# A change to a kernel

A Trainium2 kernel in raw Bass. Each change is traced through the code before it is run; then its result is given, and at the end why.

## The inputs

From the reference program:

~~~python
D_MODEL = 1024
BATCH = 1
SEQ = 1024
DEPTH = 1
HEAD_DIM = 64
N_HEADS = D_MODEL // HEAD_DIM
N_SB_HEADS = N_HEADS // 2
N_DSA_HEADS = N_HEADS - N_SB_HEADS
SB_WIDTH = N_SB_HEADS * HEAD_DIM
DSA_WIDTH = N_DSA_HEADS * HEAD_DIM
MIX_WIDTH = SB_WIDTH + DSA_WIDTH
KV_LORA = D_MODEL // 4
N_IDX_HEADS = 4
IDX_DIM = 64
TOPK_MAX = 256
Q_BLOCK = 128
D_FF = -(-8 * D_MODEL // (3 * 256)) * 256
RMS_EPS = 1e-6
IN_SIZES = (SB_WIDTH, SB_WIDTH, SB_WIDTH,
            DSA_WIDTH, KV_LORA,
            N_IDX_HEADS * IDX_DIM, IDX_DIM,
            N_IDX_HEADS)
IN_COLS = sum(IN_SIZES)
kernel_name = "hybrid_stickbreak_dsa_adaln_block"
_drawn_inputs = setup_inputs
def setup_inputs(seed: int = 0) -> dict:
    key = jax.random.key(seed)
    ks = jax.random.split(key, 20)
    nrm = lambda k, shape, s: jax.random.normal(k, shape, jnp.float32) * s
    gain = lambda k, shape: 1.0 + nrm(k, shape, 0.02)
    L, D = DEPTH, D_MODEL
    return {
        "x": nrm(ks[0], (BATCH, SEQ, D), 1.0),
        "c": nrm(ks[1], (BATCH, D), 1.0),
        "w_mod": nrm(ks[2], (L, D, 6 * D), 0.5 * D ** -0.5),
        "b_mod": nrm(ks[3], (L, 6 * D), 0.02),
        "norm1_gain": gain(ks[4], (L, D)),
        "norm2_gain": gain(ks[5], (L, D)),
        "w_in": nrm(ks[6], (L, D, IN_COLS), D ** -0.5),
        "kv_gain": gain(ks[7], (L, KV_LORA)),
        "w_uk": nrm(ks[8], (L, KV_LORA, HEAD_DIM), KV_LORA ** -0.5),
        "w_uv": nrm(ks[9], (L, KV_LORA, HEAD_DIM), KV_LORA ** -0.5),
        "sb_out_gain": gain(ks[10], (L, SB_WIDTH)),
        "dsa_out_gain": gain(ks[11], (L, DSA_WIDTH)),
        "w_o": nrm(ks[12], (L, MIX_WIDTH, D), MIX_WIDTH ** -0.5),
        "w_gate": nrm(ks[13], (L, D, D_FF), D ** -0.5),
        "w_up": nrm(ks[14], (L, D, D_FF), D ** -0.5),
        "w_down": nrm(ks[15], (L, D_FF, D), D_FF ** -0.5),
        "w_mod_final": nrm(ks[16], (D, 2 * D), 0.5 * D ** -0.5),
        "b_mod_final": nrm(ks[17], (2 * D,), 0.02),
        "final_gain": gain(ks[18], (D,)),
    }
def setup_inputs(seed=0):
    import zlib
    import numpy as np
    out = dict(_drawn_inputs(seed))
    spreads = {}
    factors = {'norm2_gain': 8.0,
     'kv_gain': 8.0,
     'sb_out_gain': 23.408,
     'dsa_out_gain': 24.233,
     'final_gain': 8.796,
     'b_mod_final': 2.94}
    for name, (base, spread) in spreads.items():
        noise = np.random.default_rng([zlib.crc32(name.encode()), seed]).standard_normal(out[name].shape)
        drawn = base * np.exp(spread * noise) if base else spread * noise
        out[name] = __import__('jax').numpy.asarray(drawn.astype(out[name].dtype))
    for name, factor in factors.items():
        out[name] = (out[name] * factor).astype(out[name].dtype)
    return out
~~~

## The kernel

This version passes the check below. Parts that the changes do not touch are left out, as marked.

~~~python
from contextlib import ExitStack
import concourse.bass as bass
from concourse import mybir
F32 = mybir.dt.float32
F32R = mybir.dt.float32r
I32 = mybir.dt.int32
ALU = mybir.AluOpType
ACT = mybir.ActivationFunctionType
AX = mybir.AxisListType
P = 128
SEQ = 1024
D = 1024
NT = SEQ // P
KD = D // P
HD = 64
NH = 8
NPAIR = NH // 2
KV = D // 4
NIH = 4
# ... lines 20 to 24 left out
HALF = SEQ // 2
# ... lines 26 to 29 left out
IKW = HD + NIH
R_BMOD, R_N1, R_N2, R_KV, R_SBG, R_DG, R_C = 0, 48, 56, 64, 66, 70, 74
NROWS = R_C + KD
def soff(i):
    return P * (i * (i + 1) // 2)
class Kit:
    def __init__(self, nc):
        self.nc, self.used = nc, []
    def sem(self, name):
        self.used.append(self.nc.alloc_semaphore(name=name))
        return self.used[-1]
# ... lines 41 to 44 left out
    def sems(self, name, n):
        return [self.sem(f"{name}{i}") for i in range(n)]
def sbuf(nc, ctx, name, shape, dt=F32):
    return ctx.enter_context(nc.sbuf_tensor(name, shape, dt))
def psum(nc, ctx, name, shape, dt=F32):
    return ctx.enter_context(nc.psum_tensor(name, shape, dt))
def phase0(nc, k, g, A):
    with ExitStack() as ctx:
        xt = sbuf(nc, ctx, "xt", [P, NT, D])
        wm = sbuf(nc, ctx, "wm", [P, 2, KD, 512])
        acc = sbuf(nc, ctx, "mod_acc", [P, 4, 512])
# ... lines 56 to 67 left out
        wm_loaded = k.sems("wm_loaded", 2)
# ... lines 69 to 75 left out
        accd = k.sem("mod_acc_done")
# ... lines 77 to 81 left out
        rs = k.sem("rstd1_ready")
# ... lines 83 to 217 left out
def tile_products(pe, ps, wh, wl, xh, xl, halves=2):
    for t in range(KD):
        for w, x in ((wh, xh), (wh, xl), (wl, xh)):
            for f in range(halves):
                s = slice(HALF * f, HALF * f + HALF)
                last = pe.matmul(ps[:, s], w[:, t, :], x[:, t, s], start=(t == 0 and w is wh and x is xh),
                                 stop=(t == KD - 1 and w is wl))
    return last
def phase1(nc, k, g, A, scr):
    with ExitStack() as ctx:
# ... lines 228 to 288 left out
        kdh = k.sem("kd_hi_ready")
        kdl = k.sem("kd_lo_ready")
# ... lines 291 to 297 left out
        units = [(i, h) for i in range(2, NT) for h in range(NIH)]
        base_spill = (128, 64)
        width = lambda n: IKW if n == T_IKW else P
        with nc.Block() as block:
# ... lines 302 to 349 left out
            def _(act):
# ... lines 351 to 401 left out
                for i in range(NT):
                    act.activation(rl[:, 0, P * i:P * i + P], ps_s[:, 1, P * i:P * i + P], ACT.Copy,
                                   scale=g.rkv[:, i:i + 1]).then_inc(kvt, 1)
# ... lines 405 to 476 left out
            def _(pe):
# ... lines 478 to 486 left out
                for i in range(NT):
                    last = pe.transpose(ps_s[:, 0, NIH * i:NIH * i + NIH], evf[HD:IKW, 0, P * i:P * i + P],
                                        g.ident[HD:IKW, HD:IKW])
                last.then_inc(wtr, 1)
# ... lines 491 to 494 left out
                for u, (i, h) in enumerate(units):
# ... lines 496 to 498 left out
                    for c in range(0, w, HALF):
# ... lines 500 to 502 left out
                        last = pe.matmul(ps_s[:, u % 2, s], q, kil[:, s], start=False, stop=True)
                    last.then_inc(zs, 1)
                project(0, T_LAT + 1)
                pe.wait_ge(sqr, 2)
                pe.wait_ge(rel, len(units))
                for i in range(NT):
                    for t in range(2):
                        last = pe.matmul(ps_s[:, 0, i:i + 1], rl[:, t, P * i:P * i + P], g.ones[:, 0:1],
                                         start=(t == 0), stop=(t == 1))
                last.then_inc(ssm, 1)
                pe.wait_ge(kvl, 1)
                pe.wait_ge(lo, T_LAT + 2)
                for i in range(NT):
                    for t in range(2):
                        for x, w in ((lath, wkh), (lath, wkl), (latl, wkh)):
                            last = pe.matmul(ps_s[:, 1, P * i:P * i + P], x[:, t, P * i:P * i + P], w[:, t],
                                             start=(t == 0 and x is lath and w is wkh), stop=(t == 1 and x is latl))
                last.then_inc(kvp, 1)
                pe.wait_ge(kvt, NT)
                for i in range(NT):
                    last = pe.transpose(ps_s[:, 0, P * i:P * i + P], rl[:, 0, P * i:P * i + P], g.ident[:])
                last.then_inc(ktr, 1)
# ... lines 525 to 528 left out
            def _(dve):
                for u, (i, h) in enumerate(units):
                    w = P * (i + 1)
                    s = g.score[:, soff(i):soff(i + 1)]
                    dve.wait_ge(rel, u + 1)
                    if h == 0:
                        dve.tensor_scalar(s, rl[:, u % 2, 0:w], g.wtok[:, i, 0:1], None, ALU.mult).then_inc(scd, 1)
                    else:
                        dve.wait_ge(scd, u)
                        dve.scalar_tensor_tensor(out=s, in0=rl[:, u % 2, 0:w], scalar=g.wtok[:, i, h:h + 1], in1=s,
                                                 op0=ALU.mult, op1=ALU.add).then_inc(scd, 1)
                dve.memset(bit[:], 1 << 30).then_inc(tk, 1)
                dve.wait_ge(dgm, NT)
                def counts(at, done):
                    for i in range(2, NT):
                        w = slice(soff(i), soff(i + 1))
                        last = dve.tensor_scalar(junk[:, w], g.score[:, w], at(i - 2), None, ALU.is_ge, ALU.add,
                                                 accum_out=cnt[:, i - 2:i - 1])
                    last.then_inc(done, 1)
# ... lines 548 to 551 left out
                dve.tensor_scalar(key[:, b], cnt[:, b], float(TOPK), -2.0 ** 31, ALU.is_lt, ALU.mult).then_inc(tk, 1)
                with dve.Fori(0, 31) as n:
# ... lines 554 to 563 left out
                    dve.tensor_scalar(keep[:, b], cnt[:, b], float(TOPK), -1.0, ALU.is_ge, ALU.mult).then_inc(tk, 1)
# ... lines 565 to 576 left out
                def then(ins):
                    ins.then_inc(sl, 1)
                    done[0] += 1
                    dve.wait_ge(sl, done[0])
                for i in range(2, NT):
                    w = P * (i + 1)
                    s = g.score[:, soff(i):soff(i + 1)]
                    t = thr[:, i - 2:i - 1].bitcast(F32)
                    o = slice(i - 2, i - 1)
                    dve.tensor_scalar(gt[:, 0:w], s, t, None, ALU.is_gt, ALU.add, accum_out=cnt[:, o])
                    then(dve.tensor_scalar(eq[:, 0:w], s, t, None, ALU.is_equal))
                    dve.tensor_scalar(need[:, o], cnt[:, o], -1.0, float(TOPK), ALU.mult, ALU.add)
                    then(dve.tensor_tensor_scan(cum[:, 0:w], eq[:, 0:w], eq[:, 0:w], 0.0, ALU.add, ALU.max))
                    then(dve.scalar_tensor_tensor(out=eq[:, 0:w], in0=cum[:, 0:w], scalar=need[:, o],
                                                  in1=eq[:, 0:w], op0=ALU.is_le, op1=ALU.mult))
                    then(dve.tensor_tensor(gt[:, 0:w], gt[:, 0:w], eq[:, 0:w], ALU.add))
                    then(dve.tensor_scalar(gt[:, 0:w], gt[:, 0:w], -1.0, BIG, ALU.add, ALU.mult))
                    then(dve.tensor_tensor(s, gt[:, 0:w], g.dist[:, SEQ - w:SEQ], ALU.add))
def phase2(nc, k, g, scr):
    GRP = [[(G, b) for b in range(4 * G + 3, -1, -1)] for G in range(2)]
    HU = sum(len(x) for x in GRP)
    NU = 2 * HU
    units = [(j, G, b) for j in range(2) for grp in GRP for G, b in grp]
# ... lines 600 to 606 left out
    diag = [b >= 4 * G for j, G, b in units]
    ZS = 5
    with ExitStack() as ctx:
# ... lines 610 to 621 left out
        tmp = sbuf(nc, ctx, "o_lo_part", [HD, 2, HALF])
# ... lines 623 to 625 left out
        loaded = k.sems("sb_loaded", 2)
# ... lines 627 to 630 left out
        ex = k.sem("z_exp")
# ... lines 632 to 639 left out
        vd = k.sem("o_added")
# ... lines 641 to 644 left out
        def sl(u):
            j, G, b = units[u]
            return slice(off(G, b), HALF)
        def psl(u):
            j, G, b = units[u]
            return slice(first[G, b] + off(G, b), first[G, b] + HALF)
        def group_end(u):
            return units[u][2] == 0
        with nc.Block() as block:
            @block.sync
            def _(sp):
                scr2 = scr.rearrange("t x p n -> (t x p) n")
                def load(i, ahead, j):
                    for dst, t0, parts in ((qh, 0, (0, 0)), (ql, 0, (1, 1)), (ks, 4, (0, 1)), (vt, 8, (0, 1))):
                        for x in range(2):
                            d = dst[HD * x:HD * x + HD, j]
                            r = (2 * t0 + ahead + parts[x]) * P + HD * j
                            src = scr2[r:r + HD, :] if i is None else scr2[bass.ds(i * P + r, HD), :]
                            sp.dma_start(d if dst is vt else d.bitcast(F32), src).then_inc(loaded[j], 16)
                load(None, 0, 0)
                load(None, 0, 1)
                with sp.Fori(0, NH - 2, 2) as i:
                    for j in range(2):
                        sp.wait_ge(vd, i * HU + (HU * (j + 1) + 2))
                        load(i, 2, j)
            @block.scalar
            def _(act):
                act.sem_inc(ar, ZS)
                act.preload_act_table_set("natural_log_exp_and_others")
                with act.Fori(0, NH // 2) as it:
                    def step(s):
                        if s in (0, HU):
                            j = s // HU
                            for x in range(2):
                                act.wait_ge(v_tr, it * 4 + (2 * j + x + 1))
                                act.activation(vs[:, j, 4 * x:4 * x + 4, :], tv[:].rearrange("p (b d) -> p b d", b=4),
                                               ACT.Copy).then_inc(v_rdy, 1)
                        u = s
                        if at(u):
                            act.wait_ge(cl, it * NU + (u + 1))
                            act.activation(e[:, u % 2, sl(u)], e[:, u % 2, sl(u)], ACT.Exp).then_inc(ex, 1)
# ... lines 686 to 691 left out
                        if at(u):
                            act.wait_ge(ex, it * NU + (u + 1))
                            act.activation(e[:, u % 2, sl(u)], e[:, u % 2, sl(u)], ACT.Ln, bias=1.0).then_inc(ln, 1)
                        u = s - 6
                        if at(u) and group_end(u):
                            q = sum(group_end(x) for x in range(u))
                            act.wait_ge(vd, it * NU + (u + 3))
                            act.wait_ge(od, it * 4 + (q + 1))
                            act.activation(tmp[:, q % 2], o[HD:P, q % 2], ACT.Copy).then_inc(tm, 1)
# ... lines 701 to 703 left out
            def _(pool):
                pool.sem_inc(plr, 2)
                pool.sem_inc(alr, 2)
                with pool.Fori(0, NH // 2) as it:
                    for s in range(NU + 4):
                        u = s - 4
                        if at(u):
                            pool.wait_ge(ahr, it * NU + (u + 1))
                            pool.wait_ge(vd, it * NU + (u + 1))
# ... lines 713 to 720 left out
            def _(dve):
                dve.sem_inc(mx, 2)
                dve.sem_inc(od, 2)
                with dve.Fori(0, NH // 2) as it:
                    for s in range(-1, NU + 7):
                        u = s - 4
                        if at(u):
                            dve.wait_ge(ar, it * NU + (u + 1 + ZS))
                            dve.wait_ge(vd, it * NU + (u + 1))
# ... lines 730 to 745 left out
                        if at(u) and group_end(u):
                            q = sum(group_end(x) for x in range(u))
                            j, G, b = units[u]
                            dve.wait_ge(tm, it * 4 + (q + 1))
                            dve.tensor_tensor(g.osb[HD * j:HD * j + HD, bass.ds(it, 1), HALF * G:HALF * G + HALF]
                                              .rearrange("p a n -> p (a n)"), o[0:HD, q % 2], tmp[:, q % 2],
                                              ALU.add).then_inc(od, 1)
            @block.tensor
            def _(pe):
                pe.sem_inc(v_rdy, 1)
                pe.sem_inc(cum, 5)
                pe.sem_inc(vd, 2)
                with pe.Fori(0, NH // 2) as it:
                    for s in range(-1, NU + 5):
                        if s in (-1, HU - 1):
                            j = (s + 1) // HU
                            pe.wait_ge(loaded[j], it * 128 + 128)
                            for x in range(2):
                                pe.wait_ge(v_rdy, it * 4 + (2 * j + x + 1))
                                for b in range(4):
                                    last = pe.transpose(tv[:, P * b:P * b + P],
                                                        vt[:, j, P * (4 * x + b):P * (4 * x + b) + P], g.ident[:])
                                last.then_inc(v_tr, 1)
                        u = s + 1
                        if at(u):
                            j, G, b = units[u]
# ... lines 772 to 775 left out
                            last = pe.matmul(z[:, u % ZS, sl(u)], kb, ql[:, j, q], start=False, stop=True)
                            if diag[u]:
                                d = slice(off(G, b), off(G, b) + P)
                                last = pe.matmul(z[:, u % ZS, d], g.bigid[:], g.tneg[:], start=False, stop=True,
                                                 skip_group_check=True)
                            last.then_inc(z_rdy, 1)
                        u = s - 2
                        if at(u):
                            j, G, b = units[u]
                            pe.wait_ge(plr, it * NU + (u + 3))
                            for c in range(4 * G + 3, b - 1, -1):
                                w = g.tneg if c == b else g.nneg
                                s_ = slice(off(G, c), HALF)
                                for part in (ph, pl):
                                    last = pe.matmul(z[:, u % ZS, s_], w[:], part[:, first[G, c] + off(G, c):first[G, c] + HALF],
                                                     start=False, stop=(c == b and part is pl), skip_group_check=True)
                            last.then_inc(cum, 1)
                        u = s - 5
                        if at(u):
                            j, G, b = units[u]
                            q = sum(group_end(x) for x in range(u))
                            pe.wait_ge(alr, it * NU + (u + 3))
                            if b == 4 * G + 3:
                                pe.wait_ge(od, it * 4 + (q + 1))
                                pe.wait_ge(v_rdy, it * 4 + (2 * j + 3))
                            for part in (ah, al):
                                last = pe.matmul(o[:, q % 2, sl(u)], vs[:, j, b], part[:, u % 2, sl(u)],
                                                 start=(b == 4 * G + 3 and part is ah), stop=(b == 0 and part is al),
                                                 skip_group_check=True)
                            last.then_inc(vd, 1)
def phase3(nc, k, g, A, scr, vecs):
    chunks = []
    units = []
    for j in range(2):
        for i in range(NT - 1, -1, -1):
            for c in range(0, i + 1, 4):
                chunks.append((len(units), j, i, c, min(4, i + 1 - c)))
# ... lines 813 to 819 stand in the diff
        pe_ = sbuf(nc, ctx, "probs", [P, 2, SEQ])
        th = sbuf(nc, ctx, "pT_hi", [P, TS, HALF], F32R)
# ... lines 822 to 831 stand in the diff
        mb = sbuf(nc, ctx, "mb2", [P, 16])
        z = psum(nc, ctx, "ps_dz", [P, 2, SEQ])
        tr = psum(nc, ctx, "ps_dt", [P, 2, HALF])
        o = psum(nc, ctx, "ps_do", [P, 2, HALF])
        loaded = k.sems("d_loaded", 2)
        zr = k.sem("dz_ready")
        nsr = k.sem("d_slope_ready")
        seen = k.sem("dz_seen")
        tt = k.sem("neg_logits_ready")
        ex = k.sem("probs_ready")
        td = k.sem("p_transposed")
        thr = k.sem("pT_hi_ready")
        tlr = k.sem("pT_lo_ready")
        vd = k.sem("d_o_added")
# ... lines 846 to 857 stand in the diff
        rowd = k.sem("row_ready")
        row_stored = k.sem("row_stored")
        mods = [(A["w_mod"][0], 2 * D + 512 * c) for c in range(8)] + [(A["w_mod_final"], 512 * c) for c in range(4)]
# ... lines 861 to 866 stand in the diff
            @block.sync
            def _(sp):
                scr2 = scr.rearrange("t x p n -> (t x p) n")
                def load(i, row, j):
                    for x in range(2):
                        r = (12 * 2 + x) * P + HD * j + row
                        src = scr2[r:r + HD, :] if i is None else scr2[bass.ds(i * 2 * P + r, HD), :]
                        sp.dma_start(qs[HD * x:HD * x + HD, j].bitcast(F32), src).then_inc(loaded[j], 16)
                for j in range(2):
                    load(None, 0, j)
                def load_mod(c):
                    if c >= 2:
                        sp.wait_ge(accd, c - 1)
                    w, col = mods[c]
                    sp.dma_start(wm[:, c % 2], w.rearrange("(t p) n -> p t n", p=P)[:, :, col:col + 512])\
                      .then_inc(wm_loaded[c % 2], 16)
                for r, b in enumerate((A["b_mod"][0:1, 2 * D:3 * D], A["b_mod"][0:1, 5 * D:6 * D],
# ... lines 884 to 900 stand in the diff
                        n = 7 * c + t - 1
                        if n >= 2:
                            pool.wait_ge(summed, n - 1)
                        pool.tensor_scalar(prod[:, n % 2], wm[:, c % 2, t], g.csil[:, t:t + 1], None, ALU.mult)\
                            .then_inc(pr, 1)
                        pool.wait_ge(pr, n + 1)
                        if t == 1:
                            pool.wait_ge(chain, c + 1)
                        else:
                            pool.wait_ge(summed, n)
                        ins = pool.tensor_tensor(acc[:, c], acc[:, c], prod[:, n % 2], ALU.add)
                        ins.then_inc(summed, 1)
                    pool.wait_ge(summed, 7 * c + 7)
                    pool.sem_inc(accd, 1)
            @block.scalar
# ... lines 916 to 927 stand in the diff
                            act.wait_ge(tt, it * NU + (s + 3))
# ... lines 929 to 943 stand in the diff
                dve.sem_inc(tlr, 2)
                dve.sem_inc(oo, 2)
                with dve.Fori(0, NH // 2) as it:
                    for j in range(2):
# ... lines 948 to 983 stand in the diff
                dve.tensor_copy(g.b2[:], mb[:, 0:8]).then_inc(mbs, 1)
                dve.scalar_tensor_tensor(out=g.a2[:], in0=mb[:, 8:16], scalar=1.0, in1=g.cols[:, R_N2:R_N2 + 8],
                                         op0=ALU.add, op1=ALU.mult).then_inc(mbs, 1)
                dve.wait_ge(row_loaded, 16 * 5)
                for n, (c, r, half, ps) in enumerate(rows):
                    x = slice(HALF * half, HALF * half + HALF)
                    dve.wait_ge(rowm, n + 1)
                    dve.tensor_tensor(row[:, r, x], ps, row[:, r, x], ALU.add).then_inc(rowd, 1)
                dve.wait_ge(rowd, len(rows))
                for half in range(2):
                    x = slice(HALF * half, HALF * half + HALF)
                    dve.scalar_tensor_tensor(out=row[:, 3, x], in0=row[:, 3, x], scalar=1.0, in1=row[:, 4, x],
                                             op0=ALU.add, op1=ALU.mult).then_inc(rowd, 1)
            @block.tensor
            def _(pe):
# ... lines 999 to 1026 stand in the diff
                            pe.wait_ge(ex, it * NU + (u + 3))
                            pe.wait_ge(tlr, it * NC + (q + 1))
                            for b in range(m):
# ... lines 1030 to 1038 stand in the diff
                pe.wait_ge(accd, 6)
                for n in range(16):
# ... lines 1041 to 1047 stand in the diff
                    pe.matmul(ps, g.ones[:, 0:1], acc[:, c], start=True, stop=True).then_inc(rowm, 1)
def phase4(nc, k, g, A, vecs):
    NF = 2 * KD
    with ExitStack() as ctx:
        wl = sbuf(nc, ctx, "wo_lo", [P, KD, D], F32R)
        wh = sbuf(nc, ctx, "wo_hi", [P, KD, D], F32R)
        oh = sbuf(nc, ctx, "oT_hi", [P, KD, SEQ], F32R)
        ol = sbuf(nc, ctx, "oT_lo", [P, KD, SEQ], F32R)
        g1 = sbuf(nc, ctx, "gate1", [P, D])
        sq = sbuf(nc, ctx, "o_sq", [P, 2, HALF])
        hf = sbuf(nc, ctx, "o_full", [P, 2, HALF])
        rb = sbuf(nc, ctx, "sb_rstd", [P, HALF])
        s4 = sbuf(nc, ctx, "sb_ss", [P, 4 * NT])
        rc = sbuf(nc, ctx, "sb_rstd_col", [P, NT])
        ss = sbuf(nc, ctx, "d_ss", [P, NT])
        ps_s = psum(nc, ctx, "ps_ss", [P, 2, HALF])
        ps_t = psum(nc, ctx, "ps_ot", [P, 2, HALF])
        ps_y = psum(nc, ctx, "ps_y", [P, 4, HALF])
        x_loaded = k.sems("x1_loaded", NT)
        wo_loaded = k.sems("wo_loaded", KD)
# ... lines 1068 to 1093 left out
        with nc.Block() as block:
# ... lines 1095 to 1103 left out
            def _(act):
# ... lines 1105 to 1109 left out
                for i in range(NT):
                    if i >= 2:
                        act.wait_ge(dss, i - 1)
                    act.activation(hf[:, i % 2], g.otok[:, i], ACT.Square, accum_out=ss[:, i:i + 1]).then_inc(dss, 1)
                for n in range(4):
                    square_sb(n)
                for i in range(NT):
                    act.wait_ge(drs, 1)
                    act.activation(g.otok[:, i], g.otok[:, i], ACT.Copy, scale=ss[:, i:i + 1]).then_inc(dsc, 1)
                    if i >= 4:
                        square_sb(i)
                for h in range(2):
                    for f in range(4):
# ... lines 1123 to 1126 left out
                        act.activation(hf[:, n % 2], ps_t[:, f % 2], ACT.Copy,
                                       scale=g.cols[:, R_DG + f:R_DG + f + 1]).then_inc(hfd, 1)
                    for t in range(4 * h, 4 * h + 4):
                        act.wait_ge(wo_loaded[t], 16)
                        act.activation(wh[:, t], g.x1[:, t], ACT.Copy).then_inc(whr, 1)
                for i in range(NT):
# ... lines 1133 to 1135 left out
                    act.activation(g.otok[:, 0:2], g.x1[:, i].rearrange("p (a n) -> p a n", a=2), ACT.Square,
                                   accum_out=g.ss2[:, i:i + 1]).then_inc(s2, 1)
            @block.gpsimd
            def _(pool):
                pool.wait_ge(dss, NT)
                pool.tensor_scalar(ss[:], ss[:], 1.0 / (NH * HD), EPS, ALU.mult, ALU.add).then_inc(dsn, 1)
# ... lines 1142 to 1144 left out
                pool.tensor_tensor(rc[:], rc[:], g.nhalf[:], ALU.pow).then_inc(srs, 1)
# ... lines 1146 to 1150 left out
            def _(pe):
# ... lines 1152 to 1165 left out
                def transposes(h):
                    pe.wait_ge(dsc, 4 * h + 4)
                    for f in range(4):
# ... lines 1169 to 1171 left out
                        for b in range(4):
                            m = pe.transpose(ps_t[:, f % 2, P * b:P * b + P], g.otok[:, 4 * h + b, P * f:P * f + P],
# ... lines 1174 to 1183 left out
                for i in range(NT):
                    pe.wait_ge(olr, KD * (i // 4) + KD)
                    b = slice(P * i, P * i + P)
                    for c in range(2):
# ... lines 1188 to 1190 left out
                        for t in range(KD):
                            for x, w in ((oh, wh), (oh, wl), (ol, wh)):
                                m = pe.matmul(ps_y[:, n % 4], x[:, t, b], w[:, t, half(c)],
                                              start=(t == 0 and x is oh and w is wh), stop=(t == KD - 1 and x is ol))
                        m.then_inc(ym, 1)
            @block.vector
            def _(dve):
# ... lines 1198 to 1206 left out
                for n in range(3):
                    dve.wait_ge(ssr, n + 1)
                    dve.tensor_tensor(s4[:, 0:NT], s4[:, 0:NT], s4[:, NT * (n + 1):NT * (n + 2)], ALU.add).then_inc(ssr, 1)
                dve.wait_ge(ssr, 4)
                dve.tensor_scalar(rc[:], s4[:, 0:NT], 1.0 / (NH * HD), EPS, ALU.mult, ALU.add).then_inc(svr, 1)
                for h in range(2):
                    dve.wait_ge(srs, 1)
                    for b in range(4):
# ... lines 1215 to 1217 left out
                        dve.tensor_scalar(sq[:, b % 2, 0:P], g.ident[:], rc[:, n:n + 1], None, ALU.mult).then_inc(dgr, 1)
# ... lines 1219 to 1224 left out
                    for f in range(NPAIR):
# ... lines 1226 to 1228 left out
                        dve.scalar_tensor_tensor(out=hf[:, n % 2], in0=g.osb[:, f, half(h)],
                                                 scalar=g.cols[:, R_SBG + f:R_SBG + f + 1], in1=rb[:],
                                                 op0=ALU.mult, op1=ALU.mult).then_inc(hfr, 1)
# ... lines 1232 to 1237 left out
                for i in range(NT):
                    dve.wait_ge(x_loaded[i], 16)
                    for c in range(2):
# ... lines 1241 to 1246 left out
                        dve.tensor_tensor(hf[:, n % 2], ps_y[:, n % 4], g1[:, half(c)], ALU.mult).then_inc(yg, 1)
                        dve.wait_ge(yg, n + 1)
                        dve.tensor_tensor(g.x1[:, i, half(c)], g.x1[:, i, half(c)], hf[:, n % 2], ALU.add)\
                           .then_inc(x1r, 1)
def phase5(nc, k, g, A, vecs, out):
# ... lines 1252 to 1255 left out
    with ExitStack() as ctx:
# ... lines 1257 to 1281 left out
        wr_loaded = k.sems("wgu_loaded", MC)
        dr_loaded = k.sem("wd_loaded")
        ssn = k.sem("ss2_scaled")
        rs = k.sem("rstd2_ready")
# ... lines 1286 to 1301 left out
        add = k.sem("down_added")
# ... lines 1303 to 1312 left out
        with nc.Block() as block:
            @block.sync
            def _(sp):
                w = [A[n][0].rearrange("(t p) n -> p t n", p=P) for n in ("w_gate", "w_up")]
                wd = A["w_down"][0]
                def load_gu(it, m):
                    for j in range(2):
                        x = w[j][:, :, P * m:P * m + P] if it is None else w[j][:, :, bass.ds(it * (MC * P) + P * m, P)]
                        sp.dma_start(wr[:, m, j], x).then_inc(wr_loaded[m], 16)
                def load_d(it):
                    x = wd[0:MC * P, :] if it is None else wd[bass.ds(it * (MC * P), MC * P), :]
# ... lines 1324 to 1342 left out
            def _(act):
                act.wait_ge(rs, 1)
                for h in range(2):
                    for b in range(4):
# ... lines 1347 to 1349 left out
                        act.activation(xh[:, b], g.x1[:, i], ACT.Copy, scale=rstd[:, i:i + 1]).then_inc(xhr, 1)
                    for t in range(KD):
# ... lines 1352 to 1355 left out
                        act.activation(sg[:, n % 2], ps_d[:, n % 4], ACT.Identity, bias=g.b2[:, t:t + 1],
                                       scale=g.a2[:, t:t + 1]).then_inc(hfr, 1)
                with act.Fori(0, NCH) as it:
                    for m in range(MC):
                        act.wait_ge(wr_loaded[m], it * 32 + 32)
                        act.wait_ge(gu, it * UN + (2 * m + 2))
                        act.activation(wh[:, m], wr[:, m], ACT.Copy).then_inc(whr, 1)
                    for u in range(UN):
# ... lines 1364 to 1366 left out
                        if u == 0:
                            act.wait_ge(dsc, it + 1)
                            act.wait_ge(dm, it * ND + ND)
                            act.activation(dh[:], dr[:], ACT.Copy).then_inc(dhr, 1)
                for i in range(NT):
                    act.wait_ge(add, (NCH - 1) * ND + 2 * i + 2 + 4)
# ... lines 1373 to 1377 left out
            def _(pool):
                pool.sem_inc(wlr, MC)
                pool.sem_inc(dlr, 1)
                pool.tensor_scalar(ssv[:], g.ss2[:], 1.0 / D, EPS, ALU.mult, ALU.add).then_inc(ssn, 1)
                pool.wait_ge(ssn, 1)
                pool.tensor_tensor(rstd[:], ssv[:], g.nhalf[:], ALU.pow).then_inc(rs, 1)
# ... lines 1384 to 1400 left out
            def _(pe):
# ... lines 1402 to 1412 left out
                with pe.Fori(0, NCH) as it:
                    for m in range(MC):
                        pe.wait_ge(wlr, it * MC + (m + 1 + MC))
                        for h in range(2):
                            u = 2 * m + h
                            pe.wait_ge(gat, it * UN + (u + 1))
                            for j, ps in ((0, ps_g), (1, ps_u)):
                                for t in range(KD):
                                    for w, x in ((wh, hh), (wh, hl), (wl, hh)):
                                        last = pe.matmul(ps[:, u % 2], w[:, m, j, t], x[:, t, half(h)],
# ... lines 1423 to 1426 left out
                    for n in range(ND):
# ... lines 1428 to 1431 left out
                        for m in range(MC):
                            for x, w in ((ah, dh), (ah, dl), (al, dh)):
                                last = pe.matmul(ps_d[:, n % 4], x[:, m, P * i:P * i + P], w[:, m, half(c)],
# ... lines 1435 to 1437 left out
            def _(dve):
# ... lines 1439 to 1449 left out
                with dve.Fori(0, NCH) as it:
                    dve.wait_ge(dr_loaded, it * 16 + 16)
                    for m in range(MC):
                        ins = dve.tensor_tensor(dr[:, m], dr[:, m], g2[:], ALU.mult)
# ... lines 1454 to 1481 left out
def emit(nc, A, out, upto=9):
    with ExitStack() as ctx:
# ... lines 1484 to 1491 left out
        g.csil = sbuf(nc, ctx, "csil", [P, KD])
# ... lines 1493 to 1495 left out
        with ExitStack() as co:
            with ExitStack() as c03:
# ... lines 1498 to 1522 left out
                g.otok = co.enter_context(nc.sbuf_tensor("o_dtok", [P, NT, NH * HD], F32, side="right"))
# ... lines 1524 to 1552 left out
~~~

## The check

Each version is built for the chip and then run in the instruction-level simulator with its race detector on. The run must end, and the outputs must be finite and agree with the reference within bounds. A version can fail by a data race, a semaphore race, a deadlock, NaN or inf, wrong values, a read of memory that it has not written, or a refusal by the build. The simulator fills memory that was never written with NaN and refuses most reads of bytes that still belong to an earlier tile.

## Change 1, to the kernel above

~~~diff
--- before.py
+++ after.py
@@ -813,7 +813,7 @@
             units.append((j, i))
     NU, NC = len(units), len(chunks)
     last_chunk = [max(q for q in range(NC) if chunks[q][0] == u) for u in range(NU)]
-    TS = 3
+    TS = 4
     with ExitStack() as ctx:
         qs = sbuf(nc, ctx, "d_q_stack", [P, 2, SEQ], F32R)
         nl = sbuf(nc, ctx, "neg_logits", [P, 2, SEQ])
@@ -822,10 +822,10 @@
         tl = sbuf(nc, ctx, "pT_lo", [P, TS, HALF], F32R)
         nm = sbuf(nc, ctx, "neg_max", [P, 2])
         sm = sbuf(nc, ctx, "prob_sum", [P, 4])
-        rs = sbuf(nc, ctx, "prob_rsum", [P, 2])
+        rs = sbuf(nc, ctx, "prob_rsum", [P, 4])
         ns = sbuf(nc, ctx, "head_nslope", [P, 2])
         tmp = sbuf(nc, ctx, "od_lo_part", [P, 2, HD])
-        wm = sbuf(nc, ctx, "wmod_b", [P, 2, KD, 512])
+        wm = sbuf(nc, ctx, "wmod_b", [P, 3, KD, 512])
         acc = sbuf(nc, ctx, "mod_acc_b", [P, 12, 512])
         prod = sbuf(nc, ctx, "mod_prod", [P, 2, 512])
         row = sbuf(nc, ctx, "mod_rows", [1, 5, D])
@@ -846,12 +846,14 @@
         rc = k.sem("d_rsum_ready")
         f1 = k.sem("d_lo_out")
         oo = k.sem("d_o_stored")
-        wm_loaded = k.sems("wmb_loaded", 2)
+        wm_loaded = k.sems("wmb_loaded", 3)
         row_loaded = k.sem("row_bias_loaded")
         chain = k.sem("modb_first_product")
         pr = k.sem("modb_product")
         summed = k.sem("modb_summed")
         accd = k.sem("modb_acc_done")
+        accv = k.sem("modb_acc_done_dve")
+        accp = k.sem("modb_acc_step_dve")
         colm = k.sem("mod2_summed")
         rowm = k.sem("row_summed")
         mbs = k.sem("mod2_biased")
@@ -861,6 +863,7 @@
         rows = [(0, 0, 0, tr[0:1, 0]), (1, 0, 1, tr[0:1, 1]), (6, 1, 0, z[0:1, 0, HALF:]), (7, 1, 1, z[0:1, 1, 0:HALF]),
                 (8, 2, 0, z[0:1, 1, HALF:]), (9, 2, 1, o[0:1, 0]), (10, 3, 0, o[0:1, 1]), (11, 3, 1, z[0:1, 0, 0:HALF])]
         STEPS = NH // 2
+        NPOOL = len(mods) - STEPS
         def of(u):
             return [q for q in range(NC) if chunks[q][0] == u]
         with nc.Block() as block:
@@ -884,17 +887,29 @@
                                        A["b_mod_final"][0:D].unsqueeze(0), A["b_mod_final"][D:2 * D].unsqueeze(0),
                                        A["final_gain"].unsqueeze(0))):
                     sp.dma_start(row[:, r], b).then_inc(row_loaded, 16)
+                def load_mod_dve(n):
+                    if n >= 1:
+                        sp.wait_ge(accv, n)
+                    w, col = mods[NPOOL + n]
+                    sp.dma_start(wm[:, 2], w.rearrange("(t p) n -> p t n", p=P)[:, :, col:col + 512])\
+                      .then_inc(wm_loaded[2], 16)
+                load_mod(0)
+                load_mod_dve(0)
+                load_mod(1)
                 for h in range(2, NH):
-                    for c in (2 * h - 4, 2 * h - 3):
-                        load_mod(c)
+                    if h < NPOOL:
+                        load_mod(h)
+                    if h % 2 == 0 and h >= 4:
+                        load_mod_dve(h // 2 - 1)
                     sp.wait_ge(zr, NT * (h - 1))
                     load(None, (h // 2) * 2 * P, h % 2)
+                load_mod_dve(STEPS - 1)
                 sp.wait_ge(rowd, 10)
                 sp.dma_start(vecs.rearrange("(o r) n -> o r n", o=1), row[:, 0:4]).then_inc(row_stored, 16)
                 sp.wait_ge(row_stored, 16)
             @block.gpsimd
             def _(pool):
-                for c in range(12):
+                for c in range(NPOOL):
                     pool.wait_ge(wm_loaded[c % 2], 16 * (c // 2 + 1))
                     pool.tensor_scalar(acc[:, c], wm[:, c % 2, 0], g.csil[:, 0:1], None, ALU.mult).then_inc(chain, 1)
                     for t in range(1, KD):
@@ -916,12 +931,7 @@
             def _(act):
                 act.sem_inc(ex, 2)
                 with act.Fori(0, NH // 2) as it:
-                    def fin(u):
-                        act.wait_ge(rc, it * NU + (u + 1))
-                        act.wait_ge(vd, it * NC + (last_chunk[u] + 1 + TS))
-                        act.activation(tmp[:, u % 2], o[:, u % 2, HD:P], ACT.Copy,
-                                       scale=rs[:, u % 2:u % 2 + 1]).then_inc(f1, 1)
-                    for s in range(NU + 2):
+                    for s in range(NU + 3):
                         if s < NU:
                             j, i = units[s]
                             w = P * (i + 1)
@@ -929,15 +939,18 @@
                             act.wait_ge(td, it * NC + (last_chunk[s - 2] + 2 if s >= 2 else 1))
                             act.activation(pe_[:, s % 2, 0:w], nl[:, s % 2, 0:w], ACT.Exp, scale=-1.0,
                                            bias=nm[:, s % 2:s % 2 + 1], accum_out=sm[:, s % 4:s % 4 + 1]).then_inc(ex, 1)
-                        for n, q in enumerate(of(s - 1)):
+                        for q in of(s - 1):
                             w = P * chunks[q][4]
                             act.wait_ge(td, it * NC + (q + 2))
                             act.wait_ge(vd, it * NC + (q + 1))
                             act.activation(th[:, q % TS, 0:w], tr[:, q % 2, 0:w], ACT.Copy).then_inc(thr, 1)
-                            if n == 0 and s >= 2:
-                                fin(s - 2)
-                        if s == NU + 1:
-                            fin(s - 2)
+                        u = s - 3
+                        if u >= 0:
+                            act.wait_ge(rc, it * NU + (u + 1))
+                            act.wait_ge(oo, it * NU + (u + 1))
+                            act.wait_ge(vd, it * NC + (last_chunk[u] + 1 + TS))
+                            act.activation(tmp[:, u % 2], o[:, u % 2, HD:P], ACT.Copy,
+                                           scale=rs[:, u % 4:u % 4 + 1]).then_inc(f1, 1)
             @block.vector
             def _(dve):
                 dve.sem_inc(tt, 2)
@@ -948,36 +961,45 @@
                         dve.wait_ge(tt, it * NU + 2)
                         dve.tensor_copy(ns[:, j:j + 1], g.nslope[:, bass.ds(it * 2 + j, 1)]).then_inc(nsr, 1)
                     dve.wait_ge(nsr, it * 2 + 2)
-                    def finish(u):
-                        j, i = units[u]
-                        dve.wait_ge(f1, it * NU + (u + 1))
-                        dve.scalar_tensor_tensor(out=g.otok[:, i, bass.ds(it * P + HD * j, HD)], in0=o[:, u % 2, 0:HD],
-                                                 scalar=rs[:, u % 2:u % 2 + 1], in1=tmp[:, u % 2], op0=ALU.mult,
-                                                 op1=ALU.add).then_inc(oo, 1)
-                    for s in range(NU + 2):
-                        if s < NU:
-                            j, i = units[s]
+                    for s in range(-1, NU + 3):
+                        u = s + 1
+                        if u < NU:
+                            j, i = units[u]
                             w = P * (i + 1)
-                            dve.wait_ge(zr, it * NU + (s + 1))
-                            dve.wait_ge(ex, it * NU + (s + 1))
+                            dve.wait_ge(zr, it * NU + (u + 1))
+                            dve.wait_ge(ex, it * NU + (u + 1))
                             dve.sem_inc(seen, 1)
-                            dve.tensor_tensor_reduce(nl[:, s % 2, 0:w], z[:, s % 2, 0:w], g.score[:, soff(i):soff(i + 1)],
+                            dve.tensor_tensor_reduce(nl[:, u % 2, 0:w], z[:, u % 2, 0:w], g.score[:, soff(i):soff(i + 1)],
                                                      ns[:, j:j + 1], 3e38, ALU.add, ALU.min,
-                                                     nm[:, s % 2:s % 2 + 1]).then_inc(tt, 1)
-                        for n, q in enumerate(of(s - 1)):
+                                                     nm[:, u % 2:u % 2 + 1]).then_inc(tt, 1)
+                        for q in of(s - 1):
                             w = P * chunks[q][4]
                             dve.wait_ge(thr, it * NC + (q + 1))
                             dve.tensor_tensor(tl[:, q % TS, 0:w], tr[:, q % 2, 0:w], th[:, q % TS, 0:w].bitcast(F32),
                                               ALU.subtract).then_inc(tlr, 1)
-                            if n == 0 and s >= 2:
-                                finish(s - 2)
-                        if s == NU + 1:
-                            finish(s - 2)
                         u = s - 1
                         if 0 <= u < NU:
                             dve.wait_ge(ex, it * NU + (u + 3))
-                            dve.wait_ge(oo, it * NU + (u + 1))
-                            dve.reciprocal(rs[:, u % 2:u % 2 + 1], sm[:, u % 4:u % 4 + 1]).then_inc(rc, 1)
+                            dve.wait_ge(oo, it * NU + max(1, u - 1))
+                            dve.reciprocal(rs[:, u % 4:u % 4 + 1], sm[:, u % 4:u % 4 + 1]).then_inc(rc, 1)
+                        u = s - 3
+                        if u >= 0:
+                            j, i = units[u]
+                            dve.wait_ge(f1, it * NU + (u + 1))
+                            dve.scalar_tensor_tensor(out=g.otok[:, i, bass.ds(it * P + HD * j, HD)], in0=o[:, u % 2, 0:HD],
+                                                     scalar=rs[:, u % 4:u % 4 + 1], in1=tmp[:, u % 2], op0=ALU.mult,
+                                                     op1=ALU.add).then_inc(oo, 1)
+                        t = s // 2
+                        if s >= 0 and s % 2 == 0 and t < KD:
+                            x = acc[:, bass.ds(it + NPOOL, 1), :].rearrange("p a n -> p (a n)")
+                            if t == 0:
+                                dve.wait_ge(wm_loaded[2], it * 16 + 16)
+                                ins = dve.tensor_scalar(x, wm[:, 2, t], g.csil[:, 0:1], None, ALU.mult)
+                            else:
+                                dve.wait_ge(accp, it * (KD - 1) + t)
+                                ins = dve.scalar_tensor_tensor(out=x, in0=wm[:, 2, t], scalar=g.csil[:, t:t + 1],
+                                                               in1=x, op0=ALU.mult, op1=ALU.add)
+                            ins.then_inc(accp if t < KD - 1 else accv, 1)
                 dve.wait_ge(colm, 1)
                 dve.tensor_tensor(mb[:], z[:, 0, 0:16], g.cols[:, 24:40], ALU.add).then_inc(mbs, 1)
                 dve.wait_ge(mbs, 1)
@@ -999,28 +1021,19 @@
                 pe.sem_inc(vd, TS)
                 pe.sem_inc(td, 1)
                 with pe.Fori(0, NH // 2) as it:
-                    def add(q):
-                        u, j, i, c, m = chunks[q]
-                        pe.wait_ge(tlr, it * NC + (q + 3))
-                        if c == 0:
-                            pe.wait_ge(oo, it * NU + (u + 1))
-                        for b in range(m):
-                            for part in (th, tl):
-                                last = pe.matmul(o[:, u % 2, 0:P], part[:, q % TS, P * b:P * b + P], g.vd[:, c + b],
-                                                 start=(c + b == 0 and part is th), stop=(c + b == i and part is tl))
-                        last.then_inc(vd, 1)
-                    for s in range(NU + 1):
-                        if s < NU:
-                            j, i = units[s]
+                    for s in range(-1, NU + 2):
+                        u = s + 1
+                        if u < NU:
+                            j, i = units[u]
                             w = P * (i + 1)
                             if i == NT - 1:
                                 pe.wait_ge(loaded[j], it * 32 + 32)
-                            pe.wait_ge(tt, it * NU + (s + 1))
+                            pe.wait_ge(tt, it * NU + (u + 1))
                             qb = qs[:, j, P * i:P * i + P]
                             for c in range(0, w, HALF):
                                 x = slice(c, min(c + HALF, w))
-                                pe.matmul(z[:, s % 2, x], qb, g.kdh[:, x], start=True, stop=False)
-                                last = pe.matmul(z[:, s % 2, x], qb, g.kdl[:, x], start=False, stop=True)
+                                pe.matmul(z[:, u % 2, x], qb, g.kdh[:, x], start=True, stop=False)
+                                last = pe.matmul(z[:, u % 2, x], qb, g.kdl[:, x], start=False, stop=True)
                             last.then_inc(zr, 1)
                         for q in of(s - 1):
                             u, j, i, c, m = chunks[q]
@@ -1030,9 +1043,16 @@
                                 last = pe.transpose(tr[:, q % 2, P * b:P * b + P],
                                                     pe_[:, u % 2, P * (c + b):P * (c + b) + P], g.ident[:])
                             last.then_inc(td, 1)
-                            if q >= 1:
-                                add(q - 1)
-                    add(NC - 1)
+                        for q in of(s - 2):
+                            u, j, i, c, m = chunks[q]
+                            pe.wait_ge(tlr, it * NC + (q + 3))
+                            if c == 0:
+                                pe.wait_ge(oo, it * NU + (u + 1))
+                            for b in range(m):
+                                for part in (th, tl):
+                                    last = pe.matmul(o[:, u % 2, 0:P], part[:, q % TS, P * b:P * b + P], g.vd[:, c + b],
+                                                     start=(c + b == 0 and part is th), stop=(c + b == i and part is tl))
+                            last.then_inc(vd, 1)
                 pe.wait_ge(tt, STEPS * NU + 2)
                 pe.wait_ge(tlr, STEPS * NC + 2)
                 pe.wait_ge(oo, STEPS * NU + 2)
@@ -1041,7 +1061,8 @@
                     m = pe.matmul(z[:, 0, n:n + 1], acc[:, 2 + n // 4, P * (n % 4):P * (n % 4) + P], g.ones[:, 0:1],
                                   start=(n == 0), stop=True, skip_group_check=True)
                 m.then_inc(colm, 1)
-                pe.wait_ge(accd, len(mods))
+                pe.wait_ge(accd, NPOOL)
+                pe.wait_ge(accv, STEPS)
                 for c, r, half, ps in rows:
                     if c == len(mods) - 1:
                         pe.wait_ge(mbs, 1)
~~~

### Trace

1. The hunks in order.
- `TS` goes from 3 to 4; `th`, `tl` and the `vd` pre-increment follow it.
- `rs` becomes [P,4]; `wm` gains slot 2.
- `wm_loaded` gets a third semaphore; `accv` and `accp` are new.
- `NPOOL = len(mods) - STEPS` = 12 - 4 = 8.
- SP: modulation loads reordered; `load_mod_dve` fills `wm[:, 2]`.
- Pool: 8 chunks instead of 12.
- ACT: `fin` moves to `s - 3` after the copies, indexes `rs` by `u % 4` and adds a wait on `oo`.
- DVE: scores one unit ahead, finish at `s - 3`, and builds `acc` rows 8 to 11.
- PE: scores at `s + 1`, transposes at `s - 1`, additions at `s - 2`.
- PE tail: waits `accd` 8 and `accv` 4.

2. Constants. Per head the chunks are 2,2,2,2,1,1,1,1, so NU = 16 and NC = 24. Unit 0 owns chunks 0,1; unit 1 owns 2,3; unit 2 owns 4,5. Starting values are ex 2, tt 2, tlr 2, oo 2, td 1, vd 4.

3. Space. Phase 3 bytes: qs, nl, pe_, th, tl at 8192 each = 40960; wm 49152; acc 24576; prod 4096; row 20480; small ones 624. The sum is 139888. Visible outside tensors suggest score 18432, otok 16384, osb 16384, kdh and kdl 8192, vd about 4096, giving about 203376. The usable space is about 208 KiB, leaving about 9.5 KB for dist (about 4096), identities and columns. The allocations in `emit` are left out, so the total cannot be closed; the printed part fits.

4. First trips. PE s=-1: `tt` 1 holds, zr = 1. DVE s=-1: zr 1 and ex 1 hold, reduce 0 makes tt 3. PE s=0 makes zr 2; DVE s=0 makes tt 4. ACT s=0 needs tt 3, td 1: ex 3. PE s=1: unit 2 needs tt 3; transposes 0,1 need ex 3 and tlr 1,2: td 3. ACT s=1: exp 1 (tt 4), then chunks 0,1 (td 2,3; vd 1,2): thr 2. DVE s=1: reduce 2 (zr 3, ex 3), subtractions 0,1: tlr 4, reciprocal 0: rc 1. PE s=2: unit 3 needs tt 4; transposes 2,3 need ex 4, tlr 3,4; additions 0,1 need tlr 3,4 and oo 1: vd 6. No wait blocks.

5. Does the late finish cycle with the additions? ACT s=3 copies chunks 4,5 after vd 5,6, then fin(0) needs rc 1, oo 1, and vd `last_chunk[0] + 1 + TS` = 6, all met by PE s=2. DVE s=3 then gets f1 1 and makes oo 3. PE s=4 adds unit 2 and needs oo 3. Generally, PE step s needs finish(s-4) from DVE step s-1, which needs additions of unit s-4 from PE step s-2. Every dependency points backwards, so no cycle.

6. One-chunk units and the j boundary: transposing q needs subtraction q-2, always in unit s-2 or older, which DVE runs by step s-1. ACT copying q needs addition q-4, in unit s-3 or older, by PE step s-1. Last trip: additions of unit 15 at PE s=17; fin(15) and finish(15) at s=18, within `range(NU + 3)` and `range(-1, NU + 3)`. The next trip's chunk 0 needs tlr it*24+1, that is subtraction 22 of the trip before. The counts carry.

7. Could a buffer be overwritten too early?
- `th` slot: `vd` >= q+1 with pre-increment 4 means addition q-4 is done. `tl` follows through `thr`.
- `nl` and `nm`: ex u+1 means exp(u-2) is done.
- `pe_`: td `last_chunk[s-2] + 2` covers unit s-2.
- `z`: tt u+1 covers reduce(u-2).
- `tmp`: oo u+1 covers finish(u-2).
- `rs`: `max(1, u - 1)` equals 2 + (u-4) + 1, so finish(u-4) is done, and f1 before it closes ACT's read.
- `sm[s % 4]`: ACT has run fin(s-4) before exp(s), so it has waited for rc of reciprocal s-4. Closed.

8. PSUM banks. PE writes `o[u%2]` for u only after finish(u-2); ACT reads that bank after its additions, and DVE reads after f1. `tr` goes PE, ACT by td, DVE by thr, back to PE by tlr. Each score buffer in `z` has its own two banks, ordered by zr and tt. The Trainium skill says two engines on one bank and quadrant collide; these handoffs prevent it.

9. The new DVE product. t = s//2 at s = 0,2,...,14 covers 0..7 once. t=0 waits `wm_loaded[2]` 16(it+1). For t >= 1, `accp` >= 7it+t, and seven increments come per trip, so each read of x follows the completed write. The Trainium skill warns that a same-engine read-after-write needs a semaphore; `accp` is that wait. t=7 posts `accv`. Rows it+8 are 8..11, disjoint from Pool's 0..7. All operands are SBUF fp32 from partition 0, with one [P,1] scalar, as other `scalar_tensor_tensor` calls use.

10. SP. Could its in-order queue deadlock? It issues `load_mod(0)`, `load_mod_dve(0)`, `load_mod(1)`, then h=2..7. h=2 needs zr 8, h=3 zr 16, both inside trip 0 with heads 0,1 loaded. h=4 needs accd 3 and accv 1, at DVE s=14 of trip 0, then issues DVE chunk 1; only then zr 24, which trip 1 reaches. h=6 needs accv 2, likewise. The tail `load_mod_dve(3)` follows head 7 (zr 48) and needs accv 3, posted in trip 2. Trip 3 then finds its data. Pool's own loads depend only on accd, which Pool itself drives. No cycle.

11. Slot 2 has one DMA in flight at a time: load n waits accv n, and t=7 comes after the accp chain, so earlier reads are finished. Thresholds 16, 32, 48, 64 are met by one DMA each. Slots 0 and 1 keep accd c-1. The `qs` loads keep zr 8(h-1), after all scores of head h-2.

12. Tail. The column products read acc rows 2..5 after accd 6. The row products use 0,1 and 6..11; `accd` 8 and `accv` 4 cover them. `mods[8..11]` are the four `w_mod_final` pieces, so values match. PE waits for tt, tlr and oo totals before reusing z, tr and o.

13. Weighing. No cycle, uncovered reuse or wrong index appeared. The riskiest new access is the DVE rebuild of `acc` from the reloaded `wm[:, 2]`, closed by `dve.wait_ge(accp, it * (KD - 1) + t)` and `sp.wait_ge(accv, n)`. The residual risk is SBUF space, since 20 KiB is added and the outside allocations are left out. The forecast is a pass.

Verdict before the run: it passes the check (chance of passing: 83 in 100).

### Result

The version passed the check.

## Why change 1 passed

A near version deadlocked:

~~~text
DeadlockException: Deadlock detected!
simulate(): machine quiescent with 32 timeline(s) still parked — deadlock:
  core 0 I-3201: parked on SemWait { wait: SyncWait { sync_type: semaphore, id: 120, ant_name: Some("dz_ready"), wait_mode: sem_ge_imm, wait_value: Some(8), wait_reg: None }, receive_overhead_ns: 0 }
  core 0 I-3355: parked on SemWait { wait: SyncWait { sync_type: semaphore, id: 133, ant_name: Some("wmb_loaded1"), wait_mode: sem_ge_imm, wait_value: Some(32), wait_reg: None }, receive_overhead_ns: 35 }
[cut]
~~~

From that version to this one:

~~~diff
--- before.py
+++ after.py
@@ -981,5 +981,5 @@
                         if 0 <= u < NU:
                             dve.wait_ge(ex, it * NU + (u + 3))
-                            dve.wait_ge(oo, it * NU + (u + 1 if u < 4 else u - 1))
+                            dve.wait_ge(oo, it * NU + max(1, u - 1))
                             dve.reciprocal(rs[:, u % 4:u % 4 + 1], sm[:, u % 4:u % 4 + 1]).then_inc(rc, 1)
                         u = s - 3
~~~

The easiest place to break was the reciprocal's wait on `oo`, which DVE itself posts and which sits ahead of `finish` in program order. At DVE step s, `reciprocal` serves u = s - 1, and the `scalar_tensor_tensor` that increments `oo` serves u = s - 3. `dve.wait_ge(oo, it * NU + max(1, u - 1))` asks for 1 at u = 0 to 2 and 2 at u = 3, both met by `dve.sem_inc(oo, 2)`. At u = 4 it asks for 3, posted by finish(0) two steps earlier. With four `rs` columns this is also enough for reuse: u - 1 = 2 + (u - 4) + 1.

The near version asked for `u + 1 if u < 4`. At u = 2 (s = 3, first trip) that is 3, but only finish(0), later in the same DVE step, raises `oo` from 2 to 3. DVE waits on itself. PE step 4 issues the scores of unit 5, so `dz_ready` reaches 6, then stops at its own `oo` wait for 3. That agrees with the message: SP is parked at `dz_ready` 8, and the `wmb_loaded1` 32 wait fits Pool's chunk 3, whose load SP has not reached. The DVE wait itself is likely in the cut part. The rule comes from the code: a wait may not need an increment that its own in-order stream issues later.

On a chip. No chip run of this version is shown, and a pass in the simulator leaves that open.

The trace in hindsight. The forecast was right. Step 7 decided the `rs` reuse count: `max(1, u - 1)` equals 2 + (u - 4) + 1. It checks that finish(u-4) is done, not that the wait can be met where it stands. Step 5 closes the cycle question through `f1`, `vd` and the PE wait on `oo`, and leaves the reciprocal's `oo` wait out, the very wait that hung the near version. In this version the conclusion holds, since finish(u-4) runs at DVE step u - 1 and the reciprocal at u + 1. One sentence of step 10 is false: Pool's loads do not depend only on `accd`, because SP issues `load_mod(h)` behind its earlier `zr` and `accv` waits, which is why Pool is parked at `wmb_loaded1` in the near version. Its conclusion stands, since each of SP's waits needs only work fed by loads that SP issued earlier. Step 3 rested on left-out `emit` allocations; the build's acceptance settles that doubt. The pass also settles in the simulator the liveness of SP's queue in step 10.

To carry over. When a software pipeline delays the step that posts a semaphore, check every wait on it in the same engine's stream, first trips included: the needed increment must be issued earlier in program order, besides being enough for the buffer reuse.
